# A change to a kernel

A Trainium2 kernel in Tile. Each change is traced through the code before it is run; then its result is given, and at the end why.

## The inputs

From the reference program:

~~~python
D_MODEL = 1024
BATCH = 1
SEQ = 512
DEPTH = 4
N_MIXERS = 4
EPS = 1e-6
CONV_WIDTH = 1024
CONV_K = 3
FOX_HEADS = 8
FOX_HEAD_DIM = 128
FOX_WIDTH = FOX_HEADS * FOX_HEAD_DIM
Q_BLOCK = 128
GDN_HEADS = 8
GDN_HEAD_DIM = 128
GDN_WIDTH = GDN_HEADS * GDN_HEAD_DIM
GDN_CONV_K = 4
GDN_CHUNK = 64
SWA_HEADS = 16
SWA_KV_HEADS = 4
SWA_GROUP = SWA_HEADS // SWA_KV_HEADS
SWA_HEAD_DIM = 64
SWA_WIDTH = SWA_HEADS * SWA_HEAD_DIM
SWA_KV_WIDTH = SWA_KV_HEADS * SWA_HEAD_DIM
WINDOW = 128
ROPE_THETA = 10000.0
N_CONV_LAYERS = (DEPTH + 3) // 4
N_FOX_LAYERS = (DEPTH + 2) // 4
N_GDN_LAYERS = (DEPTH + 1) // 4
N_SWA_LAYERS = DEPTH // 4
DEPTH_2 = 1
N_MEM = 256
SB_HEADS = 8
SB_HEAD_DIM = 64
SB_WIDTH = SB_HEADS * SB_HEAD_DIM
ML_HEADS = 4
ML_HEAD_DIM = 128
ML_WIDTH = ML_HEADS * ML_HEAD_DIM
ML_CONV = 4
ML_CHUNK = 128
XA_HEADS = 4
XA_HEAD_DIM = 128
XA_WIDTH = XA_HEADS * XA_HEAD_DIM
N_BRANCH = 3
D_FF = 2816
FF_CONV = 3
IN_TOTAL = sum(IN_SIZES)
_drawn_inputs = setup_inputs
def setup_inputs(seed=0):
    out = dict(first_inputs(seed))
    for name, value in second_inputs(seed + 1).items():
        if name != "x":
            out[name + "_2"] = value
    return out
def setup_inputs(seed=0):
    import zlib
    import numpy as np
    out = dict(_drawn_inputs(seed))
    spreads = {}
    factors = {'swa_sinks': 8.0,
     'g_mix_2': 4.313,
     'ml_conv_b_2': 64.0,
     'ml_b_i_2': 200.0,
     'ml_g_out_2': 34.358,
     'g_mem_2': 8.0,
     'xa_g_q_2': 8.0,
     'xa_g_k_2': 8.0,
     'g_ffn_2': 13.55,
     'ff_conv_b_2': 27.482}
    for name, (base, spread) in spreads.items():
        noise = np.random.default_rng([zlib.crc32(name.encode()), seed]).standard_normal(out[name].shape)
        drawn = base * np.exp(spread * noise) if base else spread * noise
        out[name] = __import__('jax').numpy.asarray(drawn.astype(out[name].dtype))
    for name, factor in factors.items():
        out[name] = (out[name] * factor).astype(out[name].dtype)
    return out
~~~

## The kernel

This version passes the check below. Parts that the changes do not touch are left out, as marked.

~~~python
import math
from collections import OrderedDict
from contextlib import ExitStack, contextmanager
import numpy as np
import concourse.bass as bass
from concourse import mybir
F32 = mybir.dt.float32
F32R = mybir.dt.float32r
BF16 = mybir.dt.bfloat16
I32 = mybir.dt.int32
AF = mybir.ActivationFunctionType
ALU = mybir.AluOpType
AX = mybir.AxisListType
PSUM = bass.MemoryType.PSUM
DRAM = bass.MemoryType.DRAM
P = 128
S = 512
D = 1024
NK = 8
NT = 4
EPS = 1e-6
NEG = -1e30
NW = 3
def fm_units(w, order):
    kk, n = w.shape
    u = w.reshape(kk // P, P, n // P, P).transpose(2, 1, 0, 3)
    u = u.reshape(n // P, P, kk)
    return u[np.asarray(order)]
def tm_units(w):
    kk, n = w.shape
    u = w.reshape(kk // 256, 2, P, n // 512, 512).transpose(3, 0, 2, 1, 4)
    return u.reshape(-1, P, 1024)
def small_units(w):
    kk, n = w.shape
    return w.reshape(kk // P, P, n).transpose(1, 0, 2).reshape(P, -1)
def head_rows(v):
    v = np.asarray(v)
    return np.tile(v, P // v.shape[0]).reshape(P, 1)
def cols_of(v):
    return np.asarray(v).reshape(-1, P).T
def rep_of(v):
    v = np.asarray(v).reshape(1, -1)
    return np.broadcast_to(v, (P, v.shape[1]))
def pack(inp):
# ... lines 45 to 131 left out
    cons = {
        "c": OrderedDict(
            ident=np.eye(P),
            ones=np.ones((P, P)),
            freq=np.tile(inv, (P, 1)),
# ... lines 137 to 167 left out
class Stream:
    def __init__(self, kb, look=NW - 1):
        self.kb, self.look = kb, look
        self.plan, self.ready, self.pos, self.done = [], [], 0, 0
        self.slot, self.unit = 0, None
    def add(self, src, n, base=0):
        for i in range(n):
            self.plan.append(src if n == 1 else src[base + i])
    def fetch(self):
        kb, nc = self.kb, self.kb.nc
        i = self.done
        self.done += 1
        n = self.plan[i].shape[-1]
        raw = kb.wp.tile([P, 1024], F32, tag="raw", name=f"raw{i}", bufs=3)[:, :n]
        nc.sync.dma_start(raw, self.plan[i])
        hi = kb.wp.tile([P, 1024], F32R, tag="whi", name=f"whi{i}", bufs=NW)[:, :n]
        lo = kb.wp.tile([P, 1024], F32R, tag="wlo", name=f"wlo{i}", bufs=NW)[:, :n]
        nc.scalar.copy(hi, raw)
        nc.vector.tensor_sub(lo, raw, hi.bitcast(F32))
        self.ready.append((hi, lo))
    def tile(self):
        if self.slot % 8 == 0:
            self.unit = self.next()
        c = slice(self.slot % 8 * P, (self.slot % 8 + 1) * P)
        self.slot += 1
        return self.unit[0][:, c], self.unit[1][:, c]
    def next(self):
        while self.done < min(self.pos + 1 + self.look, len(self.plan)):
            self.fetch()
        r = self.ready[self.pos]
        self.ready[self.pos] = None
        self.pos += 1
        return r
class KB:
    def __init__(self, ctx, tc, aps, off, coff):
        self.ctx, self.tc, self.nc, self.aps = ctx, tc, tc.nc, aps
        self.off, self.coff = off, coff
        pool = lambda *a, **k: ctx.enter_context(tc.tile_pool(*a, **k))
# ... lines 206 to 212 left out
        self.stage = ("pa", 4)
        nc = self.nc
        a = aps["cols"]
        self.cols = self.cp.tile([P, a.shape[1]], F32, name="cols")
# ... lines 217 to 221 left out
        self.nhalf = self.cp.tile([P, 16], F32, name="nhalf")
# ... lines 223 to 225 left out
        self.identb = self.cp.tile([P, P], BF16, name="identb")
        nc.vector.tensor_copy(self.identb, self.ident)
    def load_cons(self, grp, pool):
        a = self.aps[grp]
        t = pool.tile([P, -(-a.shape[1] // 16) * 16], F32, name=f"cons_{grp}")[:, :a.shape[1]]
        self.nc.gpsimd.dma_start(t, a)
        self.cons[grp] = t
    def col(self, key, j=None):
        o, n = self.off[key]
        return self.cols[:, o:o + n] if j is None else self.cols[:, o + j:o + j + 1]
    def con(self, key):
        grp, o, n = self.coff[key]
        return self.cons[grp][:, o:o + n]
    def n(self, s):
        self.uid += 1
        return f"{s}{self.uid}"
    @contextmanager
    def scope(self, cons=None, banks=5):
        old = self.lp, self.sp, self.pa, self.stage
        with ExitStack() as c:
            self.stage = ("pa", banks)
            if banks:
                self.pa = c.enter_context(self.tc.tile_pool(name=self.n("pa"), bufs=banks, space=PSUM))
            self.lp = c.enter_context(self.tc.tile_pool(name=self.n("lp"), bufs=2))
            self.sp = c.enter_context(self.tc.tile_pool(name=self.n("sp"), bufs=4))
            if cons:
                self.load_cons(cons, self.lp)
            yield
        self.lp, self.sp, self.pa, self.stage = old
    def big(self, name, dt=F32, bufs=2, shape=None):
        shape = list(shape or [P, S])
        if len(shape) > 2 or shape[1] % 16 == 0:
            return self.lp.tile(shape, dt, tag=name, name=self.n(name), bufs=bufs)
        n = shape[1]
        return self.lp.tile([shape[0], -(-n // 16) * 16], dt, tag=name, name=self.n(name), bufs=bufs)[:, :n]
    def glob(self, name, dt=F32, bufs=1):
        return self.ap.tile([P, S], dt, tag=name, name=self.n(name), bufs=bufs)
    def small(self, shape, name, bufs=4, dt=F32):
        return self.sp.tile(shape, dt, tag=name, name=self.n(name), bufs=bufs)
    def acc(self, name="pj"):
        return self.pj.tile([P, S], F32, tag="pj", name=self.n(name))
    def att(self, name="pa"):
        tag, bufs = self.stage
        return self.pa.tile([P, S], F32, tag=tag, name=self.n(name), bufs=bufs)
    def mm3(self, out, a, b, start, stop):
        nc = self.nc
        (ah, al), (bh, bl) = a, b
        nc.tensor.matmul(out, ah, bh, start=start, stop=False)
        nc.tensor.matmul(out, ah, bl, start=False, stop=False)
        self.last = nc.tensor.matmul(out, al, bh, start=False, stop=stop)
    def split(self, src, name, scale=None, bufs=8, new=None):
        nc = self.nc
        new = new or self.big
        hi = new(name + "h", F32R, bufs)
        lo = new(name + "l", F32R, bufs)
        if scale is None:
            nc.scalar.copy(hi, src)
            nc.vector.tensor_sub(lo, src, hi.bitcast(F32))
        else:
            nc.scalar.activation(hi, src, AF.Copy, scale=scale)
            nc.vector.scalar_tensor_tensor(lo, src, scale, hi.bitcast(F32), ALU.mult, ALU.subtract)
        return hi, lo
    def fm(self, h, nk=NK):
        wh, wl = self.W.next()
        ps = self.acc()
        for k in range(nk):
            c = slice(k * P, (k + 1) * P)
            self.mm3(ps, (wh[:, c], wl[:, c]), h[k], k == 0, k == nk - 1)
        return ps
    def fm_tiles(self, h):
        ps = self.acc()
        for k in range(len(h)):
            self.mm3(ps, self.W.tile(), h[k], k == 0, k == len(h) - 1)
        return ps
    def tm(self, h, nt=NT):
        ps = [self.acc() for _ in range(min(nt, 3))]
# ... lines 302 to 312 left out
    def norm_begin(self):
        self.h, self.sq = [], None
    def norm_chunk(self, x, gain):
        nc = self.nc
        self.h.append(self.split(x, "h", gain, new=self.glob))
        if self.sq is None:
            self.sq = s = self.glob("sqa")
        else:
            s = self.glob("sq")
        nc.scalar.activation(s, x, AF.Square)
        if s is self.sq:
            pass
        else:
            nc.vector.tensor_add(self.sq, self.sq, s)
    def rstd_col(self, sq, n, scale=None, nt=NT):
        nc = self.nc
        ps = self.att("ms")
        for t in range(nt):
            nc.tensor.matmul(ps[:, t:t + 1], sq[:, t * P:(t + 1) * P], self.ones[:, 0:1], start=True, stop=True)
        m = self.gs.tile([P, NT], F32, tag="ms", name=self.n("ms"))
# ... lines 333 to 338 left out
        rc = self.gs.tile([P, 16], F32, tag="rcol", name=self.n("rcol"), bufs=3)[:, :NT]
        nc.gpsimd.tensor_tensor(rc[:, :nt], m[:, :nt], self.nhalf[:, :nt], ALU.pow)
        return rc
    def col_bcast(self, rc, name):
        nc = self.nc
        dg = self.glob("sq")
        for t in range(NT):
            nc.vector.tensor_scalar_mul(dg[:, t * P:(t + 1) * P], self.ident, rc[:, t:t + 1])
        ps = self.att("bc")
        nc.tensor.matmul(ps, self.ones, dg, start=True, stop=True)
        b = self.glob(name)
        nc.scalar.copy(b, ps)
        return b
    def norm_end(self):
        self.rc = self.rstd_col(self.sq, D)
        self.rb = self.col_bcast(self.rc, "rb")
    def silu_z(self, bufs=3):
        nc = self.nc
        zps = self.fm(self.h)
        z = self.big("z", bufs=bufs)
        nc.vector.tensor_mul(z, zps, self.rb)
        nc.scalar.activation(z, z, AF.Silu)
        return z
    def silu_z_tanh(self, bufs=3):
        nc = self.nc
        zps = self.fm(self.h)
        z = self.big("z", bufs=bufs)
        nc.vector.scalar_tensor_tensor(z, zps, 0.5, self.rb, ALU.mult, ALU.mult)
        t = self.big("zt", bufs=2)
        nc.scalar.activation(t, z, AF.Tanh)
        nc.vector.scalar_tensor_tensor(z, t, 1.0, z, ALU.add, ALU.mult)
        return z
    def gate(self, y, z, col=None):
        nc = self.nc
        gg = self.big("gg", bufs=1)
        if col is None:
            nc.vector.tensor_mul(gg, y, z)
        else:
            nc.vector.scalar_tensor_tensor(gg, y, col, z, ALU.mult, ALU.mult)
        return self.split(gg, "g")
    def load_x(self, k):
        x = self.glob("x", bufs=3)
        self.nc.sync.dma_start(x, self.x[k])
        return x
    def out_proj(self, g, gain, scale=None):
        nc = self.nc
        self.norm_begin()
        new = [None] * NK
        for m in range(NK):
            x = self.load_x(m)
            if scale is not None:
                nc.vector.scalar_tensor_tensor(x, x, self.col("nwf", m), scale, ALU.mult, ALU.mult)
            ps = self.fm_tiles(g)
            nc.vector.tensor_add(x, ps, x)
            if gain is None:
                nc.sync.dma_start(self.aps["out"][m], x)
                continue
            new[m] = self.dp.tile([P, S], F32, name=self.n("xd"), tag="xd", bufs=16)
            nc.sync.dma_start(new[m], x)
            if gain == "nwf":
                self.norm_chunk_final(x, m)
            else:
                self.norm_chunk(x, self.col(gain, m))
        self.x = new
# ... lines 403 to 429 left out
    def bcast_rows(self, rows, n, name):
        nc = self.nc
        d = self.dp.tile([n, S], F32, name=self.n(name))
        nc.gpsimd.dma_start(d, rows)
        def get(r, bufs=2):
            b = self.big(name, bufs=bufs)
            nc.sync.dma_start(b, d[r:r + 1, :].to_broadcast([P, S]))
            return b
        return get
    def small_fm(self, n, h):
        hi, lo = self.W.next()
        ps = self.acc()
        for k in range(NK):
            c = slice(k * n, (k + 1) * n)
            self.mm3(ps[:n, :], (hi[:, c], lo[:, c]), h[k], k == 0, k == NK - 1)
        return ps
    def fox_layer(self):
# ... lines 447 to 449 left out
        H = 8
# ... lines 451 to 455 left out
        def values(half):
            ps = self.tm(h)
            for t in range(NT):
                v[half][t] = self.big("v", bufs=8)
                nc.scalar.activation(v[half][t], ps[t], AF.Copy, scale=rc[:, t:t + 1])
# ... lines 461 to 471 left out
        for hd in range(H):
# ... lines 473 to 481 left out
            for i in range(NT):
                n = (i + 1) * P
                ps = self.att("s")
                if i:
                    self.mm3(ps[:, :n], (qs[0][:, i * P:n], qs[1][:, i * P:n]), (ks[0][:, :n], ks[1][:, :n]), True, True)
                else:
                    nc.tensor.matmul(ps[:, :n], q[:, i * P:n], k[:, :n], start=True, stop=True)
                nc.tensor.matmul(ps[:, i * P:n], self.identb, causb, start=False, stop=True, skip_group_check=True)
                sb = self.big(f"s{i}", shape=[P, n])
                nc.vector.tensor_tensor_reduce(sb[:, :n], ps[:, :n], bias[:, :n], 1.0, -3e38, ALU.add, ALU.max, mx[:, i:i + 1])
                sx.append(sb)
            nm = self.small([P, NT], "nm")
            nc.vector.tensor_scalar_mul(nm, mx, -1.0)
            sm = self.small([P, NT], "sm")
            for i in range(NT):
                n = (i + 1) * P
                nc.scalar.activation(sx[i][:, :n], sx[i][:, :n], AF.Exp, bias=nm[:, i:i + 1], accum_out=sm[:, i:i + 1])
            ri = self.small([P, NT], "ri")
            nc.vector.reciprocal(ri, sm)
            for i in range(NT):
                n = (i + 1) * P
                nc.vector.tensor_scalar_mul(sx[i][:, :n], sx[i][:, :n], ri[:, i:i + 1])
            pts = []
            for kb in range(NT):
                ps = self.att("pt")
                for i in range(kb, NT):
                    nc.tensor.transpose(ps[:, i * P:(i + 1) * P], sx[i][:, kb * P:(kb + 1) * P], self.ident)
                pt = self.big(f"pt{kb}", shape=[P, S - kb * P])
                nc.scalar.copy(pt, ps[:, kb * P:])
                pts.append(pt)
            ops = self.att("o")
            for kb in range(NT):
                vv = v[hd // 4][kb][:, (hd % 4) * P:(hd % 4 + 1) * P]
                nc.tensor.matmul(ops[:, kb * P:], vv, pts[kb], start=kb == 0, stop=True, skip_group_check=True)
            g.append(self.gate(ops, z))
        self.out_proj(g, "nw2")
    def neg_log_sigmoid(self, x, n):
        nc = self.nc
        a = self.big("la", bufs=1)
        nc.scalar.activation(a[:n], x[:n], AF.Abs)
        nc.scalar.preload_act_table_set("natural_log_exp_and_others")
        nc.scalar.activation(a[:n], a[:n], AF.Exp, scale=-1.0)
        nc.scalar.activation(a[:n], a[:n], AF.Ln, bias=1.0)
        nc.vector.tensor_scalar_min(x[:n], x[:n], 0.0)
        nc.vector.tensor_sub(a[:n], a[:n], x[:n])
        return a
    def conv_taps(self, u, key, j, n, name="y", bias=None, bufs=2):
        nc = self.nc
        y = self.big(name, bufs=bufs)
        if bias is None:
            nc.vector.tensor_scalar_mul(y, u[:, 0:S], self.col(f"{key}0", j))
        else:
            nc.vector.tensor_scalar(y, u[:, 0:S], self.col(f"{key}0", j), bias, ALU.mult, ALU.add)
        for t in range(1, n):
            nc.vector.scalar_tensor_tensor(y, u[:, t:t + S], self.col(f"{key}{t}", j), y, ALU.mult, ALU.add)
        return y
    def t4(self, src, name, dst=None):
        ps = self.att(name)
        for t in range(NT):
            c = slice(t * P, (t + 1) * P)
            self.nc.tensor.transpose(ps[:, c], src[:, c], self.ident)
        return ps
    def sumsq4(self, ps, name, tmp="sqs"):
        nc = self.nc
        s = self.big(tmp, bufs=1)
        nc.scalar.activation(s, ps, AF.Square)
        r = self.small([P, NT], name)
        nc.vector.tensor_reduce(r, s.rearrange("p (t d) -> p t d", t=NT), AX.X, ALU.add)
        return r
    def rsqrt_small(self, r, scale, eps, name, n=NT):
        nc = self.nc
        m = self.small([P, n], name + "m")
        nc.vector.tensor_scalar(m, r, scale, eps, ALU.mult, ALU.add)
        o = self.small([P, n], name)
        nc.gpsimd.tensor_tensor(o, m, self.nhalf[:, :n], ALU.pow)
        return o
    def gdn_layer(self):
        nc = self.nc
        self.stage = ("pa", 2)
        self.norm_end()
        h, rb, rc = self.h, self.rb, self.rc
        H = 8
        self.stage = ("pa", 2)
        bps = self.small_fm(40, h)
        rows = self.big("E", shape=[40, S])
# ... lines 567 to 571 left out
        A = slice(32, 40)
# ... lines 573 to 583 left out
        for t in range(NT):
            c = slice(t * P, (t + 1) * P)
            nc.vector.tensor_tensor_scan(rows[A, c], self.ones[A], lb[A, c], 0.0, ALU.mult, ALU.add)
        Gb = self.bcast_rows(rows[A], H, "Gb")
# ... lines 588 to 603 left out
        for u in us:
            nc.gpsimd.memset(u[:, 0:3], 0.0)
        blk = [slice(t * P, (t + 1) * P) for t in range(NT)]
        os_, g, NZ = [], [], 2
        def conv_silu(i, hd):
            ps = self.fm(h)
            u = us[(3 * hd + i) % 2]
            nc.vector.tensor_mul(u[:, 3:], ps, rb)
            y = self.conv_taps(u, "gw", i * 8 + hd, 4, f"y{i}", bufs=3)
            nc.scalar.activation(y, y, AF.Silu)
            return y, u[:, 3:]
        late = []
        def finish():
            on, z = late.pop()
            old, self.stage = self.stage, ("pc", 1)
            with self.tc.issue_after(self.last.ins):
                ot = self.t4(on, "ot")
            if z is not None:
                g.append(self.gate(ot, z, self.col("gon")))
            else:
                o = self.big("o", bufs=NZ)
                nc.scalar.activation(o, ot, AF.Copy, scale=self.col("gon"))
                os_.append(o)
            self.stage = old
        for hd in range(H):
            self.stage = ("pa", 2)
            G = Gb(hd, 2)
            dc, dT = self.big("dc", bufs=3), self.big("dT", bufs=3)
# ... lines 632 to 657 left out
            for t in range(NT):
                nc.tensor.matmul(kk[:, blk[t]], knT[:, blk[t]], knT[:, blk[t]], start=True, stop=True)
            for t in range(NT):
                c = blk[t]
                nc.vector.scalar_tensor_tensor(dc[:, c], kk[:, c], nb[:, t, hd:hd + 1], dc[:, c], ALU.mult, ALU.mult)
            X = self.block_inverses(dc)
            nc.gpsimd.tensor_mul(v4(kn)[:, :NT - 1], v4(kn)[:, :NT - 1], kd[:, :NT - 1].unsqueeze(2).to_broadcast([P, NT - 1, P]))
            vT, _ = conv_silu(2, hd)
            vps = self.t4(vT, "vt")
            bv = vT
            for t in range(NT):
# ... lines 669 to 673 left out
            for t in range(NT):
                nc.tensor.matmul(kq[:, blk[t]], knT[:, blk[t]], qT[:, blk[t]], start=True, stop=True)
            At = dT
            nc.vector.tensor_mul(At, kq, dT)
            qd = qT
            nc.gpsimd.tensor_mul(qd, qT, G)
            z = self.silu_z(2) if hd < H - NZ else None
            self.stage = ("pb", 1)
            with self.tc.issue_after(self.last.ins):
                E = self.unit_inverse_T(dc, X)
            self.stage = ("po", 1)
            ops = self.att("o")
            self.stage = ("pc", 1)
            so = self.small([P, NT], "sso", 2)
            Sx = None
            for t in range(NT):
# ... lines 690 to 692 left out
                else:
                    ks = self.att("ks")
                    nc.tensor.matmul(ks[:, :P], knT[:, c], Sx, start=True, stop=True)
                    rr = self.small([P, P], "r", 2)
                    nc.vector.scalar_tensor_tensor(rr, ks[:, :P], nbe[:, t, hd:hd + 1], bv[:, c], ALU.mult, ALU.add)
                vn_ps = self.att("vn")
                nc.tensor.matmul(vn_ps[:, :P], E[:, c], rr, start=True, stop=True)
                vn = self.small([P, P], "vn", 2)
                nc.scalar.copy(vn, vn_ps[:, :P])
                if t < NT - 1:
                    ds_ps = self.att("ds")
                    nc.tensor.matmul(ds_ps[:, :P], kn[:, c], vn, start=True, stop=True)
                    Sn = self.small([P, P], "S", 2)
                    if t == 0:
# ... lines 707 to 709 left out
                if t > 0:
                    nc.tensor.matmul(ops[:, c], qd[:, c], Sx, start=True, stop=False)
                nc.tensor.matmul(ops[:, c], At[:, c], vn, start=t == 0, stop=True)
                jk = self.small([P, P], "jk", 1)
                nc.scalar.activation(jk, ops[:, c], AF.Square, accum_out=so[:, t:t + 1])
                if t < NT - 1:
                    Sx = Sn
# ... lines 717 to 721 left out
            for t in range(NT):
                nc.scalar.activation(on[:, blk[t]], ops[:, blk[t]], AF.Copy, scale=ro[:, t:t + 1])
            late.append((on, z))
        finish()
        self.stage = ("pa", 2)
        for o in os_:
            g.append(self.gate(o, self.silu_z(2)))
        self.out_proj(g, "nw3")
    def sumsq_fm(self, src, s):
        nc = self.nc
        nc.scalar.activation(s, src, AF.Square)
        ps = self.att("ss")
        for t in range(NT):
            nc.tensor.matmul(ps[:, t:t + 1], s[:, t * P:(t + 1) * P], self.ones[:, 0:1], start=True, stop=True)
        return ps[:, :NT]
    def block_inverses(self, N):
        nc = self.nc
        B = 16
        v4 = lambda a: a.rearrange("p (t d) -> p t d", t=NT)
        d1 = self.small([P, NT, 2, B], "d1", 1)
        for r in range(4):
            c = slice(32 * r, 32 * r + 32)
            nc.scalar.copy(d1[c].rearrange("p t a b -> p t (a b)"), v4(N)[c, :, c])
        half = self.con("half").rearrange("p (a b) -> p a b", a=2).unsqueeze(1).to_broadcast([P, NT, 2, B])
# ... lines 746 to 748 left out
        dd = self.dp.tile([P, NT * B], F32, name=self.n("dd"), tag="dd", bufs=2)
# ... lines 750 to 753 left out
        X = self.small([P, NT, B], "X", 2)
        nc.gpsimd.tensor_copy(X, self.con("e16").unsqueeze(1).to_broadcast([P, NT, B]))
        tmp = self.small([P, NT, B], "tmp", 2)
        for j in range(B - 1):
            n = B - 1 - j
            for a in (slice(0, 2), slice(2, 4)):
                nc.vector.tensor_mul(tmp[:, a, :n], lb[:, j + 1:, a, j].rearrange("p i t -> p t i"), X[:, a, j:j + 1].to_broadcast([P, 2, n]))
            for a in (slice(0, 2), slice(2, 4)):
                nc.vector.tensor_add(X[:, a, j + 1:], X[:, a, j + 1:], tmp[:, a, :n])
        return X
    def unit_inverse_T(self, N, X):
# ... lines 765 to 768 left out
        for s in (16, 32, 64):
            X2 = self.big("E", shape=[P, NT, P]) if s == 64 else self.small([P, NT, 2 * s], f"X{2 * s}", 1)
            nc.gpsimd.tensor_scalar_mul(X2[:, :, :s], X, self.con(f"even{s}"))
            if s == 16:
# ... lines 773 to 781 left out
                for t in range(NT):
                    nc.tensor.matmul(zp[:, t * s:(t + 1) * s], off[:, t * P:(t + 1) * P], X[:, t], start=True, stop=True)
                nc.scalar.copy(z, zp[:, :NT * s])
                ep = self.att("e")
                for t in range(NT):
                    nc.tensor.matmul(ep[:, t * s:(t + 1) * s], Dm[:, t * P:(t + 1) * P], z[:, t * s:(t + 1) * s], start=True, stop=True)
                ev = ep[:, :NT * s].rearrange("p (t c) -> p t c", t=NT)
                nc.vector.scalar_tensor_tensor(X2[:, :, s:], X, self.con(f"odd{s}"), ev, ALU.mult, ALU.add)
            else:
                nc.scalar.activation(X2[:, :, s:], X, AF.Copy, scale=self.con(f"odd{s}"))
                dz = self.att("dz")
                Dz = self.small([P, S], "Dm", 1)
                rows = [(slice(r, r + s), slice(r, r + 2 * s)) for r in range(0, P, 2 * s)]
                w = NT * s
                for lo, pair in rows:
                    for t in range(NT):
                        c = slice(t * s, (t + 1) * s)
                        nc.tensor.matmul(dz[lo, c], X[pair, t], self.ident[pair, lo], start=True, stop=True)
                        c = slice(w + t * s, w + (t + 1) * s)
                        nc.tensor.matmul(dz[lo, c], N[pair, t * P + lo.start:t * P + lo.stop], X2[pair, t, s:], start=True, stop=True)
                    nc.scalar.copy(Dz[lo, :2 * w], dz[lo, :2 * w])
                ep = self.att("e")
                for lo, pair in rows:
                    for t in range(NT):
                        c = slice(t * s, (t + 1) * s)
                        nc.tensor.matmul(ep[lo, c], Dz[lo, c], Dz[lo, w + t * s:w + (t + 1) * s], start=True, stop=True)
                    nc.scalar.copy(X2[lo, :, s:], ep[lo, :w].rearrange("p (t c) -> p t c", t=NT))
            X = X2
        return X.rearrange("p t c -> p (t c)")
    def rope_tables(self):
        nc = self.nc
        with ExitStack() as c:
            tp = c.enter_context(self.tc.tile_pool(name="rope", bufs=1))
            pi = tp.tile([P, NT], I32, name="pos_i")
            nc.gpsimd.dma_start(pi, self.aps["pos"])
            pf = tp.tile([P, NT], F32, name="pos_f")
            nc.vector.tensor_copy(pf, pi)
            ang = tp.tile([P, NT, 32], F32, name="ang")
            for t in range(NT):
                nc.vector.tensor_scalar_mul(ang[:, t], self.con("freq"), pf[:, t:t + 1])
            c1, c2 = 6.28125, 0.0019350051879882812
            c3 = 2 * math.pi - c1 - c2
            big = 1.5 * 2.0 ** 23
            for name, quarter in (("sin", 0.0), ("cos", 0.25)):
                k = tp.tile([P, NT, 32], F32, name=f"k_{name}")
                r = self.cp.tile([P, NT, 32], F32, name=f"rope_{name}")
                nc.vector.tensor_scalar(k, ang, 1.0 / (2 * math.pi), quarter, ALU.mult, ALU.add)
                nc.vector.tensor_scalar_add(k, k, big)
                nc.vector.tensor_scalar_add(k, k, -big)
                nc.vector.scalar_tensor_tensor(r, k, -c1, ang, ALU.mult, ALU.add)
                nc.vector.scalar_tensor_tensor(r, k, -c2, r, ALU.mult, ALU.add)
                nc.vector.scalar_tensor_tensor(r, k, -c3, r, ALU.mult, ALU.add)
                if quarter:
                    nc.vector.tensor_scalar_add(r, r, math.pi / 2)
                nc.vector.tensor_scalar(r, r, 3.1415925, -3.1415925, ALU.min, ALU.max)
                nc.scalar.activation(r, r, AF.Sin)
                setattr(self, "rope_" + name, r)
    def swa_layer(self):
        nc = self.nc
        self.stage = ("s", 3)
        self.norm_end()
        h, rb, rc = self.h, self.rb, self.rc
        cr, sr = self.small([P, NT, 64], "cr", 1), self.small([P, NT, 64], "sr", 1)
        for t in range(NT):
            col = rc[:, t:t + 1]
            nc.vector.tensor_scalar_mul(cr[:, t, :32], self.rope_cos[:, t], col)
            nc.vector.tensor_scalar_mul(sr[:, t, 32:], self.rope_sin[:, t], col)
        nc.vector.tensor_copy(cr[:, :, 32:], cr[:, :, :32])
        nc.vector.tensor_scalar_mul(sr[:, :, :32], sr[:, :, 32:], -1.0)
        def rope(ps, t, n, outs):
            p3 = ps.rearrange("p (n d) -> p n d", n=n)
            a, b = self.big("ra", F32, 1, [P, n, 64]), self.big("rb", F32, 1, [P, n, 64])
            bc = lambda v: v.unsqueeze(1).to_broadcast([P, n, v.shape[1]])
            nc.vector.tensor_mul(a, p3, bc(cr[:, t]))
            nc.vector.tensor_mul(b[:, :, :32], p3[:, :, 32:], bc(sr[:, t, :32]))
            nc.vector.tensor_mul(b[:, :, 32:], p3[:, :, :32], bc(sr[:, t, 32:]))
            for o in outs:
                nc.vector.tensor_add(o, a, b)
        vt, kt = [], []
        ps = self.tm(h)
        for t in range(NT):
            k2 = self.big("s", bufs=8, shape=[P, 4, 2, 64])
            rope(ps[t][:, :256], t, 4, [k2[:, :, 0], k2[:, :, 1]])
            kt.append(k2)
            v = self.big("vtm", bufs=4, shape=[P, 256])
            nc.scalar.activation(v, ps[t][:, 256:], AF.Copy, scale=rc[:, t:t + 1])
            vt.append(v)
        kT, qT = [], []
        for g in range(4):
            ps = self.att("kT")
            for t in range(NT):
                nc.tensor.transpose(ps[:, t * P:(t + 1) * P], kt[t][:, g].rearrange("p a d -> p (a d)"), self.ident)
            k = self.big("kT", bufs=4)
            nc.scalar.copy(k, ps)
            kT.append(k)
        for half in range(2):
            ps = self.tm(h)
            qt = []
            for t in range(NT):
                q = self.big("pt", bufs=4)
                rope(ps[t], t, 8, [q.rearrange("p (n d) -> p n d", n=8)])
                qt.append(q)
            for j in range(4):
                ps = self.att("qT")
                for t in range(NT):
                    nc.tensor.transpose(ps[:, t * P:(t + 1) * P], qt[t][:, j * P:(j + 1) * P], self.ident)
                q = self.big("qT", bufs=8)
                nc.scalar.activation(q, ps, AF.Copy, scale=0.125)
                qT.append(q)
        band = self.con("band")
        sink = self.col("sink")
        g = []
        for p in range(8):
            z = self.silu_z_tanh()
            q, k, kv = qT[p], kT[p // 2], p // 2
            mx, sm = self.small([P, NT, 2], "mx", 2), self.small([P, NT, 2], "sm", 2)
            sx = []
            for n in range(NT):
                lo = P if n == 0 else 0
                self.stage = ("s", 3)
                ps = self.att("s")
                sb = self.big("s", bufs=8, shape=[P, 2, 256])
                for j in range(2):
                    r = slice(64 * j, 64 * j + 64)
                    o = ps[:, 256 * j + lo:256 * j + 256]
                    nc.tensor.matmul(o, q[r, n * P:(n + 1) * P], k[r, (n - 1) * P + lo:(n + 1) * P], start=True, stop=True)
                    nc.vector.tensor_tensor_reduce(sb[:, j, lo:], o, band[:, lo:], 1.0, -3e38, ALU.add, ALU.max, mx[:, n, j:j + 1])
                sx.append(sb)
            sk = sink[:, 2 * p:2 * p + 2].unsqueeze(1).to_broadcast([P, NT, 2])
            nm, es = self.small([P, NT, 2], "nm", 2), self.small([P, NT, 2], "es", 2)
            nc.vector.tensor_tensor(mx, mx, sk, ALU.max)
            nc.vector.tensor_sub(es, sk, mx)
            nc.vector.tensor_scalar_mul(nm, mx, -1.0)
            nc.scalar.activation(es, es, AF.Exp)
            for n in range(NT):
                lo = P if n == 0 else 0
                for j in range(2):
                    nc.scalar.activation(sx[n][:, j, lo:], sx[n][:, j, lo:], AF.Exp, bias=nm[:, n, j:j + 1], accum_out=sm[:, n, j:j + 1])
            nc.vector.tensor_add(sm, sm, es)
            ri = self.small([P, NT, 2], "ri", 2)
            nc.vector.reciprocal(ri, sm)
            self.stage = ("o", 1)
            ops = self.att("o")
            for n in range(NT):
                lo = P if n == 0 else 0
                nc.vector.tensor_mul(sx[n][:, :, lo:], sx[n][:, :, lo:], ri[:, n].unsqueeze(2).to_broadcast([P, 2, 256 - lo]))
            for m in range(NT):
                ne = min(2, NT - m)
                self.stage = ("pt", 1)
                ps = self.att("pt")
                for j in range(2):
                    for e in range(ne):
                        c = slice((2 * j + e) * P, (2 * j + e + 1) * P)
                        nc.tensor.transpose(ps[:, c], sx[m + e][:, j, (1 - e) * P:(2 - e) * P], self.ident)
                pt = self.big("pt", bufs=4, shape=[P, 2, 2, P])
                nc.scalar.copy(pt[:, :, :ne], ps.rearrange("p (j e q) -> p j e q", j=2, e=2)[:, :, :ne])
                for j in range(2):
                    nc.tensor.matmul(ops[64 * j:64 * j + 64, m * P:(m + ne) * P], vt[m][:, kv * 64:kv * 64 + 64], pt[:, j, :ne].rearrange("p e q -> p (e q)"),
                                     start=m == 0, stop=True, skip_group_check=True)
            g.append(self.gate(ops, z))
        self.mem_split(self.mp)
        self.out_proj(g, "nwf")
    def norm_chunk_final(self, x, m):
        nc = self.nc
        if m == 0:
            self.gg = self.cp.tile([P, 32], F32, name="gg_mix")[:, :NK]
            nc.vector.tensor_mul(self.gg, self.col("nwf"), self.col("gmix"))
            self.sq2 = None
        self.norm_chunk(x, self.gg[:, m:m + 1])
        s = self.glob("sqb") if self.sq2 is None else self.glob("sq")
        nc.scalar.activation(s, x, AF.Square, scale=self.col("nwf", m))
        if self.sq2 is None:
            self.sq2 = s
        else:
            e = nc.vector if m == NK - 1 else nc.gpsimd
            e.tensor_add(self.sq2, self.sq2, s)
    def norm_end_final(self):
        nc = self.nc
        r1 = self.rstd_col(self.sq, D)
        r2 = self.rstd_col(self.sq2, D, r1)
        rc = self.gs.tile([P, 16], F32, tag="rcol", name=self.n("rcol"), bufs=3)[:, :NT]
        nc.vector.tensor_mul(rc, r1, r2)
        self.rc = rc
        self.rb = self.col_bcast(rc, "rb")
        self.rb1 = self.col_bcast(r1, "sqb")
    def mem_split(self, pool):
        nc = self.nc
        hi, lo = pool.tile([P, NK, 256], F32R, name="mem_hi"), pool.tile([P, NK, 256], F32R, name="mem_lo")
        self.mem_sq = ss = pool.tile([P, 256], F32, name="mem_sq")
        self.mem = [(hi[:, k], lo[:, k]) for k in range(NK)]
        for j in range(0, NK, 2):
            raw = self.glob("x", bufs=3)
            nc.gpsimd.dma_start(raw, self.aps["memT"][:, j:j + 2].rearrange("p k m -> p (k m)"))
            sq = self.glob("sq")
            nc.scalar.activation(sq, raw, AF.Square)
            for i in range(2):
                r, q, c = raw[:, i * 256:(i + 1) * 256], sq[:, i * 256:(i + 1) * 256], self.col("gmem", j + i)
                nc.scalar.activation(hi[:, j + i], r, AF.Copy, scale=c)
                nc.vector.scalar_tensor_tensor(lo[:, j + i], r, c, hi[:, j + i].bitcast(F32), ALU.mult, ALU.subtract)
                if j + i:
                    nc.vector.tensor_add(ss, ss, q)
                else:
                    nc.vector.tensor_copy(ss, q)
    def xa_memory(self):
# ... lines 986 to 988 left out
        with self.scope(banks=2):
# ... lines 990 to 994 left out
            for t in range(2):
# ... lines 996 to 1002 left out
                for j in range(4):
                    c = slice(j * P, (j + 1) * P)
                    nc.scalar.activation(kn[:, c], ps[t][:, c], AF.Copy, scale=rk[:, j:j + 1])
                kt = self.t4(kn, "kt")
# ... lines 1007 to 1010 left out
    def xa_heads(self):
        nc = self.nc
        out = []
        with self.scope():
            for hd in range(4):
# ... lines 1016 to 1019 left out
                nc.scalar.activation(sq, q, AF.Square)
                self.stage = ("m", 1)
                ms = self.att("ms")
                for t in range(NT):
                    nc.tensor.matmul(ms[:, t:t + 1], sq[:, t * P:(t + 1) * P], self.ones[:, 0:1], start=True, stop=True)
                rq = self.rsqrt_small(ms[:, :NT], 1.0 / P, EPS, "rq")
                nc.vector.tensor_scalar_mul(rq, rq, 1.0 / math.sqrt(P))
                mx, sm = self.small([P, NT], "mx", 2), self.small([P, NT], "sm", 2)
                self.stage = ("s", 3)
                ss = []
                for a in range(2):
                    s = self.att("s")
                    for t in (2 * a, 2 * a + 1):
                        nc.tensor.matmul(s[:, (t % 2) * 256:(t % 2 + 1) * 256], q[:, t * P:(t + 1) * P], self.kTm[:, hd], start=True, stop=True)
                    nc.vector.tensor_reduce(mx[:, 2 * a:2 * a + 2], s.rearrange("p (t m) -> p t m", t=2), AX.X, ALU.max)
                    ss.append(s)
                nb = self.small([P, NT], "nb", 2)
                nc.vector.scalar_tensor_tensor(nb, mx, -1.0, rq, ALU.mult, ALU.mult)
                pr = self.big("p", F32, 2, [P, NT, 256])
                for t in range(NT):
# ... lines 1040 to 1042 left out
                for t in range(NT):
                    nc.vector.tensor_scalar_mul(pr[:, t], pr[:, t], ri[:, t:t + 1])
                self.stage = ("pt", 1)
                pts = []
                for mb in range(2):
                    ps = self.att("pt")
                    for t in range(NT):
                        nc.tensor.transpose(ps[:, t * P:(t + 1) * P], pr[:, t, mb * P:(mb + 1) * P], self.ident)
                    pt = self.big(f"pt{mb}")
                    nc.scalar.copy(pt, ps)
                    pts.append(pt)
                self.stage = ("m", 1)
                o = self.att("o")
                for mb in range(2):
                    nc.tensor.matmul(o, self.vm[mb][:, hd * P:(hd + 1) * P], pts[mb], start=mb == 0, stop=mb == 1)
                y = self.yp.tile([P, S], F32, tag="y", name=self.n("y"), bufs=12)
                nc.scalar.copy(y, o)
                out.append(y)
        return out
    def ml_heads(self):
# ... lines 1063 to 1065 left out
        H = 4
        with self.scope():
            self.stage = ("s", 3)
            ps = self.small_fm(36, h)
            A, F = slice(0, 4), slice(32, 36)
# ... lines 1071 to 1086 left out
            M = self.big("M", bufs=1, shape=[4, S])
            zero = self.small([P, 1], "zero", 1)
            nc.gpsimd.memset(zero, 0.0)
            nc.vector.tensor_tensor_scan(M, rows[A], zero[A].to_broadcast([4, S]), 0.0, ALU.max, ALU.max)
            nc.vector.tensor_sub(rows[F], nB, M)
            nc.vector.tensor_scalar_mul(M, M, -1.0)
# ... lines 1093 to 1114 left out
            for hd in range(H):
# ... lines 1116 to 1135 left out
                for b in range(NT):
# ... lines 1137 to 1140 left out
                    if w > P:
                        nc.scalar.activation(dd[:, P:], nM[:, (b + 1) * P:], AF.Exp, bias=a)
                    self.stage = ("s", 3)
                    ps = self.att("s")
                    nc.tensor.matmul(ps[:, :w], k[:, b * P:(b + 1) * P], q[:, b * P:], start=True, stop=True)
                    nc.vector.scalar_tensor_tensor(dd, ps[:, :w], 0.25 / math.sqrt(128), dd, ALU.mult, ALU.mult)
                    ws.append(dd)
                hn = self.big("hn", bufs=1)
                for a in range(2):
                    self.stage = ("n", 1)
                    ps = self.att("num")
                    p3 = ps[:, :258].rearrange("p (t d) -> p t d", t=2)
# ... lines 1153 to 1156 left out
                    nc.scalar.activation(den, p3[:, :, 128], AF.Abs)
                    nc.vector.tensor_tensor(den, den, guard[:, 2 * a:2 * a + 2, hd], ALU.max)
                    rd = self.small([P, 2], "rd", 2)
                    nc.vector.reciprocal(rd, den)
# ... lines 1161 to 1168 left out
                    for t in range(2):
                        nc.scalar.activation(hn[:, (2 * a + t) * P:(2 * a + t + 1) * P], p3[:, t, :128], AF.Copy, scale=r[:, t:t + 1])
                self.stage = ("ht", 1)
                ht = self.t4(hn, "ht")
                nc.vector.tensor_scalar(og, og, 1.0, gcol[:, hd:hd + 1], ALU.add, ALU.mult)
                y = self.yp.tile([P, S], F32, tag="y", name=self.n("y"), bufs=12)
# ... lines 1175 to 1177 left out
    def sb_heads(self):
# ... lines 1179 to 1181 left out
        with self.scope():
            self.stage = ("z", 4)
            maskb = self.big("maskb", BF16, 1, [P, P])
            nc.vector.tensor_copy(maskb, self.con("striT4"))
# ... lines 1186 to 1196 left out
            for p in range(4):
# ... lines 1198 to 1200 left out
                nc.vector.tensor_mul(k, kps, rb)
                qs, ks = self.split(q, "q", bufs=1), self.split(k, "k", bufs=1)
                self.stage = ("o", 1)
                ops = self.att("o")
                sps = [[None] * NT for _ in range(2)]
                for b in reversed(range(NT)):
                    w = S - b * P
                    wts = []
                    for j in range(2):
                        r = slice(64 * j, 64 * j + 64)
                        self.stage = ("z", 4)
                        z = self.att("z")
                        if b < 3:
                            self.mm3(z[:, :w], [x[r, b * P:(b + 1) * P] for x in ks], [x[r, b * P:] for x in qs], True, True)
                        else:
                            nc.tensor.matmul(z[:, :w], k[r, b * P:(b + 1) * P], q[r, b * P:], start=True, stop=True)
                        e = self.big("e", bufs=4, shape=[P, w])
                        first = nc.scalar.activation(e, z[:, :w], AF.Abs)
# ... lines 1219 to 1222 left out
                        nc.scalar.activation(e, e, AF.Ln, bias=1.0)
                        nc.vector.scalar_tensor_tensor(e, z[:, :w], 0.0, e, ALU.max, ALU.add)
                        nc.vector.tensor_mul(e[:, :P], e[:, :P], self.con("stri014"))
                        hi, lo = self.big(f"sh{b}", F32R, 2, [P, w]), self.big(f"sl{b}", F32R, 2, [P, w])
                        nc.scalar.copy(hi, e)
                        nc.vector.tensor_sub(lo, e, hi.bitcast(F32))
                        sps[j][b] = (hi, lo)
                        for c in reversed(range(b, NT)):
                            u = ntri if c == b else nones
                            for part in sps[j][c]:
                                nc.tensor.matmul(z[:, (c - b) * P:w], u, part, start=False, stop=True, skip_group_check=True)
                        nc.tensor.matmul(z[:, :P], self.identb, maskb, start=False, stop=True, skip_group_check=True)
                        wt = self.big(f"w{b}", shape=[P, w])
                        nc.scalar.activation(wt, z[:, :w], AF.Exp)
                        wts.append(wt)
                    for j in range(2):
                        c = slice(p * P + 64 * j, p * P + 64 * j + 64)
                        nc.tensor.matmul(ops[64 * j:64 * j + 64, b * P:], v[b][:, c], wts[j], start=b == NT - 1, stop=True, skip_group_check=True)
                y = self.yp.tile([P, S], F32, tag="y", name=self.n("y"), bufs=12)
                nc.scalar.copy(y, ops)
                out.append(y)
        return out
    def mix_layer(self):
        nc = self.nc
        with self.scope("c4", banks=0):
            self.yp = self.lp
            self.xa_memory()
            with self.scope(banks=1):
                self.norm_end_final()
            ys = [None] * 3
            ys[2] = self.xa_heads()
            ys[1] = self.ml_heads()
            ys[0] = self.sb_heads()
            with self.scope(banks=0):
                ysp = [[self.split(y, f"y{i}", bufs=4) for y in yy] for i, yy in enumerate(ys)]
                mg = []
                for m in range(0, NK, 2):
                    gt = []
                    for j in range(2):
                        for b in range(3):
                            ps = self.fm(self.h)
                            t = self.big("gt", bufs=6)
                            nc.vector.tensor_mul(t, ps, self.rb)
                            nc.scalar.activation(t, t, AF.Tanh, scale=0.5)
                            gt.append(t)
                    acc = [self.yp.tile([P, S], F32, tag="y", name=self.n("acc"), bufs=12) for _ in range(2)]
                    for b in range(3):
                        for j in range(2):
                            ps = self.fm_tiles(ysp[b])
                            t = gt[3 * j + b]
                            if b == 0:
                                nc.vector.scalar_tensor_tensor(acc[j], t, 1.0, ps, ALU.add, ALU.mult)
                            else:
                                nc.vector.scalar_tensor_tensor(t, t, 1.0, ps, ALU.add, ALU.mult)
                                nc.gpsimd.tensor_add(acc[j], acc[j], t)
                    mg += acc
            with self.scope(banks=0):
                self.out_proj([self.split(a, "mg", 0.5) for a in mg], "gffn", self.rb1)
    def ffn_layer(self):
        nc = self.nc
        self.norm_end()
        us = [self.big(f"u{i}", F32, 1, [P, S + 2]) for i in range(3)]
        for u in us:
            nc.gpsimd.memset(u[:, 0:2], 0.0)
        g = []
        n = 0
        for j in range(22):
            ys = []
            for i in range(2):
                ps = self.fm(self.h)
                u = us[n % 3]
                n += 1
                nc.vector.tensor_mul(u[:, 2:], ps, self.rb)
                y = self.conv_taps(u, "ffw", i * 22 + j, 3, f"y{i}", self.col("ffb", i * 22 + j))
                ys.append(y)
            nc.scalar.activation(ys[1], ys[1], AF.Silu)
            nc.vector.tensor_mul(ys[0], ys[0], ys[1])
            def at(name, dt, bufs, n=j % 16):
                if name[-1] == "l":
                    return self.big(name, dt, bufs)
                return self.big(name, dt, bufs, [P, S + 16])[:, n:n + S]
            g.append(self.split(ys[0], "g", bufs=22, new=at))
        self.out_proj(g, None)
def build(tc, aps, off, coff, layers=range(6)):
    with ExitStack() as ctx:
        kb = KB(ctx, tc, aps, off, coff)
        nc = tc.nc
        W = kb.W
        plan = [[("w0", 0, 40)], [("w1", 0, 4), ("w1f", 0, 1), ("w1", 4, 36)], [("w2f", 0, 1), ("w2", 0, 40)], [("w3", 0, 28)],
                [("w4m", 0, 8), ("w4", 0, 4), ("w4f", 0, 1), ("w4", 4, 28), ("w5", 0, 44)], [("w6", 0, 66)]]
        for i, units in enumerate(plan):
            if i in layers:
                for n, at, k in units:
                    W.add(aps[n], k, at)
        kb.x = [aps["xT"][k] for k in range(NK)]
        kb.norm_begin()
        for k in range(NK):
            if k in (0, 2, 4):
                W.fetch()
            x = kb.load_x(k)
            if layers[0] == 4:
                kb.norm_chunk_final(x, k)
            else:
                kb.norm_chunk(x, kb.col(f"nw{layers[0]}" if layers[0] < 4 else "gffn", k))
        fns = [kb.conv_layer, kb.fox_layer, kb.gdn_layer, kb.swa_layer]
        for i in range(4):
            if i in layers:
                if i == 3:
                    kb.mp = ctx.enter_context(tc.tile_pool(name="mp", bufs=1))
                with kb.scope(f"c{i}" if i else None):
                    fns[i]()
            if i == 0:
                kb.rope_tables()
        if 4 in layers:
            if 3 not in layers:
                kb.mp = ctx.enter_context(tc.tile_pool(name="mp", bufs=1))
                kb.mem_split(kb.mp)
            kb.mix_layer()
        if 5 in layers:
            with kb.scope():
                kb.ffn_layer()
        else:
            for k in range(NK):
                nc.sync.dma_start(aps["out"][k], kb.x[k])
def kernel(**inputs):
# ... lines 1348 to 1353 left out
    for k, v in arrays.items():
        aps[k] = nc.dram_tensor(f"in_{k}_dram", v.shape, mybir.dt.from_np(v.dtype), kind="ExternalInput").ap()
    aps["out"] = nc.dram_tensor("out_0_dram", (NK, P, S), F32, kind="ExternalOutput").ap()
# ... lines 1357 to 1362 left out
~~~

## The check

Each version is built for the chip and then run in the instruction-level simulator with its race detector on. The run must end, and the outputs must be finite and agree with the reference within bounds. A version can fail by a data race, a semaphore race, a deadlock, NaN or inf, wrong values, a read of memory that it has not written, or a refusal by the build. The simulator fills memory that was never written with NaN and refuses most reads of bytes that still belong to an earlier tile. Tile gives a tile its slot at its first write; tiles of one tag take their slots in the order in which the code first writes them, while other ready work may be reordered; a deadlock over slots is found when the kernel is built.

## Change 1, to the kernel above

~~~diff
--- before.py
+++ after.py
@@ -838,7 +838,7 @@
                 setattr(self, "rope_" + name, r)
     def swa_layer(self):
         nc = self.nc
-        self.stage = ("s", 3)
+        self.stage = ("s", 4)
         self.norm_end()
         h, rb, rc = self.h, self.rb, self.rc
         cr, sr = self.small([P, NT, 64], "cr", 1), self.small([P, NT, 64], "sr", 1)
@@ -896,17 +896,22 @@
             q, k, kv = qT[p], kT[p // 2], p // 2
             mx, sm = self.small([P, NT, 2], "mx", 2), self.small([P, NT, 2], "sm", 2)
             sx = []
-            for n in range(NT):
-                lo = P if n == 0 else 0
-                self.stage = ("s", 3)
-                ps = self.att("s")
-                sb = self.big("s", bufs=8, shape=[P, 2, 256])
-                for j in range(2):
-                    r = slice(64 * j, 64 * j + 64)
-                    o = ps[:, 256 * j + lo:256 * j + 256]
-                    nc.tensor.matmul(o, q[r, n * P:(n + 1) * P], k[r, (n - 1) * P + lo:(n + 1) * P], start=True, stop=True)
-                    nc.vector.tensor_tensor_reduce(sb[:, j, lo:], o, band[:, lo:], 1.0, -3e38, ALU.add, ALU.max, mx[:, n, j:j + 1])
-                sx.append(sb)
+            for n0 in (0, 2):
+                self.stage = ("s", 4)
+                pair = [self.att("s") for _ in range(2)]
+                for n in (n0, n0 + 1):
+                    lo = P if n == 0 else 0
+                    for j in range(2):
+                        r = slice(64 * j, 64 * j + 64)
+                        c = (n - n0) * 256
+                        nc.tensor.matmul(pair[j][:, c + lo:c + 256], q[r, n * P:(n + 1) * P], k[r, (n - 1) * P + lo:(n + 1) * P], start=True, stop=True)
+                for n in (n0, n0 + 1):
+                    lo = P if n == 0 else 0
+                    sb = self.big("s", bufs=8, shape=[P, 2, 256])
+                    for j in range(2):
+                        c = (n - n0) * 256
+                        nc.vector.tensor_tensor_reduce(sb[:, j, lo:], pair[j][:, c + lo:c + 256], band[:, lo:], 1.0, -3e38, ALU.add, ALU.max, mx[:, n, j:j + 1])
+                    sx.append(sb)
             sk = sink[:, 2 * p:2 * p + 2].unsqueeze(1).to_broadcast([P, NT, 2])
             nm, es = self.small([P, NT, 2], "nm", 2), self.small([P, NT, 2], "es", 2)
             nc.vector.tensor_tensor(mx, mx, sk, ALU.max)
@@ -925,9 +930,10 @@
             for n in range(NT):
                 lo = P if n == 0 else 0
                 nc.vector.tensor_mul(sx[n][:, :, lo:], sx[n][:, :, lo:], ri[:, n].unsqueeze(2).to_broadcast([P, 2, 256 - lo]))
+            pts = []
             for m in range(NT):
                 ne = min(2, NT - m)
-                self.stage = ("pt", 1)
+                self.stage = ("s", 4)
                 ps = self.att("pt")
                 for j in range(2):
                     for e in range(ne):
@@ -935,9 +941,14 @@
                         nc.tensor.transpose(ps[:, c], sx[m + e][:, j, (1 - e) * P:(2 - e) * P], self.ident)
                 pt = self.big("pt", bufs=4, shape=[P, 2, 2, P])
                 nc.scalar.copy(pt[:, :, :ne], ps.rearrange("p (j e q) -> p j e q", j=2, e=2)[:, :, :ne])
-                for j in range(2):
-                    nc.tensor.matmul(ops[64 * j:64 * j + 64, m * P:(m + ne) * P], vt[m][:, kv * 64:kv * 64 + 64], pt[:, j, :ne].rearrange("p e q -> p (e q)"),
-                                     start=m == 0, stop=True, skip_group_check=True)
+                pts.append(pt)
+                if m % 2 == 0:
+                    continue
+                for i in (m - 1, m):
+                    ne = min(2, NT - i)
+                    for j in range(2):
+                        nc.tensor.matmul(ops[64 * j:64 * j + 64, i * P:(i + ne) * P], vt[i][:, kv * 64:kv * 64 + 64], pts[i][:, j, :ne].rearrange("p e q -> p (e q)"),
+                                         start=i == 0, stop=True, skip_group_check=True)
             g.append(self.gate(ops, z))
         self.mem_split(self.mp)
         self.out_proj(g, "nwf")
@@ -1297,11 +1308,7 @@
                 ys.append(y)
             nc.scalar.activation(ys[1], ys[1], AF.Silu)
             nc.vector.tensor_mul(ys[0], ys[0], ys[1])
-            def at(name, dt, bufs, n=j % 16):
-                if name[-1] == "l":
-                    return self.big(name, dt, bufs)
-                return self.big(name, dt, bufs, [P, S + 16])[:, n:n + S]
-            g.append(self.split(ys[0], "g", bufs=22, new=at))
+            g.append(self.split(ys[0], "g", bufs=22))
         self.out_proj(g, None)
 def build(tc, aps, off, coff, layers=range(6)):
     with ExitStack() as ctx:
~~~

### Trace

1. Hunks in order.
 - a) `swa_layer` opens with `self.stage = ("s", 4)` instead of `("s", 3)`. This is PSUM tag "s" of pool `pa`, used by `norm_end` and by the kT and qT transposes.
 - b) The score loop now runs over `n0 in (0, 2)` with `pair`, two "s" banks. Head j goes to `pair[j]` and block n to columns `(n - n0) * 256`. Four matmuls come first, then four `tensor_tensor_reduce`.
 - c) The probability transposes draw their bank from `("s", 4)` instead of `("pt", 1)`, and a list `pts` is made.
 - d) The value matmuls for m-1 and m are issued together on odd m, reading `pts[i]`.
 - e) In `ffn_layer` the helper `at` goes, and `split(ys[0], "g", bufs=22)` uses `self.big`.

2. PSUM banks. The layer runs under `kb.scope(f"c{i}" ...)`, whose default is `banks=5`. A `[P, S]` F32 tile is 512 × 4 = 2048 bytes, one bank. The old tags were s 3, pt 1 and o 1, which is 5. The new tags are s 4 and o 1, again 5. Does any `att` in this layer still name "pt" or 3? In the new text the stages set are `("s", 4)` at the top, `("s", 4)` in the score loop, `("o", 1)` before `ops`, and `("s", 4)` in the m loop. `silu_z_tanh` uses `acc`, a different pool, and so does `tm` for three of its tiles; its fourth is an `att` under the stage `("s", 4)`. No sixth bank is requested, and one tag never carries two values of bufs.

3. Score matmuls, p=0, n0=0.
 - n=0: lo=128, c=0. The output is `pair[j][:, 128:256]`. The keys are `(n - 1) * P + lo` = 0 to 128, so 128 columns on both sides.
 - n=1: lo=0, c=256. The output is `pair[j][:, 256:512]` with keys 0:256.
 - n0=2, n=2: output 0:256, keys 128:384.
 - n0=2, n=3: output 256:512, keys 256:512.
 The stationary operand `q[r, n * P:(n + 1) * P]` gives 128 output partitions. Widths agree and nothing leaves the bank.

4. Each of these has `start=True`, and two land in one bank. Does the second destroy the first? The Trainium skill's PSUM page says that such a matmul clears the written bits of the bank but leaves the data. No matmul accumulates onto the n0 block afterwards, so its numbers remain for the reduce.

5. Row tiles. With r = 0:64 and 64:128 the two heads use different row halves of the array. The PSUM page warns that different row tiles must not write one bank at once, and Tile gives two TensorE writes queue order only. Here j=0 always writes `pair[0]` and j=1 always writes `pair[1]`. They are two live tiles, hence two banks. Within `pair[0]`, n0 and n0+1 use the same row half. The hazard could return through slot reuse, when a slot that held `pair[1]` later holds a row-0 tile. Between them stand the vector reads of the old tile, which its release depends on, so the old matmuls have finished by then.

6. Vector reads against TensorE writes of the same bank. All writes to `pair[0]` precede, in the code, `pair[j][:, c + lo:c + 256]` being read. Tile orders same-bank accesses by two engines, so the reduce for n0 waits for the n0+1 matmul as well. The next matmul into that slot belongs to a new tile and waits for release. The ranges read, 128:256 and 256:512 for n0=0, are the ranges written; columns 0:128 of the first pair stay unread.

7. The reduce itself has `pair[j]` from PSUM, `band[:, lo:]` from SBUF, output `sb[:, j, lo:]` in SBUF, and `mx[:, n, j:j + 1]` as accumulator. There is one PSUM tensor input, which is legal. Widths for n=0 are 128, 128 and 128. All eight entries of `mx` are written over n=0..3, j=0..1, before `tensor_tensor(mx, mx, sk, ALU.max)`. `sx` receives blocks in the order 0, 1, 2, 3, so later indexing holds. The "s" SBUF tiles keep bufs=8 and the order of first writes.

8. Can the four "s" slots jam? Take them as s0..s3. First pair: s0, s1. Second pair: s2, s3. Transpose banks for m=0..3 take s0..s3 once the reduces have read them. The first writes follow the code order: `pair[0]` by (n0, j=0), then `pair[1]` by (n0, j=1). Freeing the pairs needs DVE output into `sb`, whose eight slots hold this p's four blocks and the preceding ones. Those earlier ones are freed by transposes issued earlier. A transpose bank is freed by the `scalar.copy` into `pt`. No holder waits on a later tile of the same tag, so no cycle forms.

9. Transposes. For m=0, ne=2: e=0 reads `sx[0][:, j, 128:256]` and e=1 reads `sx[1][:, j, 0:128]`. The unwritten left half of `sx[0]` is not touched. For m=2: `sx[2]` right half and `sx[3]` left half. For m=3, ne=1: columns 0:128 and 256:384 are written, and the copy takes `[:, :, :ne]`, exactly those.

10. Delayed value matmuls. On m=0 the loop continues. On m=1 it runs i=0 and i=1; on m=3 it runs i=2 and i=3. `ne` is recomputed per i (2, 2, 2, 1) and reset at the next m, so reuse of the name does no harm. Does a held `pt` get overwritten? The SBUF tag "pt" has bufs=4; at most two tiles wait, and a slot is released only after its last reader. While waiting for `pts[0]`, `pts[1]` gets another slot, so the hold cannot stall itself.

11. Accumulation in `ops`. i=0 starts both halves, partitions 0:64 and 64:128, over columns 0:256. These are different quadrants, so each start clears only its own bits. i=1 covers 128:384: it adds on 128:256 and overwrites on 256:384, where the bits are clear. i=2 covers 256:512: it adds, then overwrites 384:512. i=3 adds to 384:512. The order per column is the old one, and `gate(ops, z)` comes after all eight. The contraction uses all 128 rows, so only the column tile differs between j=0 and j=1; that is permitted in one bank.

12. `ffn_layer`. `split` calls `new(name + "h", F32R, bufs)`, and `big(name, dt, bufs)` takes these in that order. Shape `[P, 512]` replaces a 528-wide tile sliced at `n:n + S`, so "gh" shrinks by 64 bytes per buffer. All 22 pairs stay live for `out_proj`, and 22 buffers exist for each of "gh" and "gl". `fm_tiles` slices `h[k]` whole, with no reliance on the offset. `at` has no other caller in the printed lines.

13. Other readers of the changed state. `mem_split` and `out_proj` use `glob`, `acc` and `dp`; `norm_chunk_final` uses `glob` and `split`. None calls `att`, so the trailing stage `("s", 4)` matters to nobody before `scope` restores it. Part of `rstd_col` is left out, though its printed `att("ms")` needs one bank of the tag.

14. Weighing. No fault was found. The riskiest new access is the pair of row-tiled score matmuls going out back to back; it is closed by `pair[j][:, c + lo:c + 256]`, which gives each row half its own bank. The held `pts` come next, closed by bufs=4. The expectation is that the version builds, runs clean and returns the same numbers.

Verdict before the run: it passes the check (chance of passing: 94 in 100).

### Result

The version passed the check. It also gave the right result on a Trainium2 chip.

## Why change 1 passed

A near version failed with a data race:

~~~text
PsumBankConflict: PSUM bank conflict (core 0): PE WRITE(s1352_8636) and the earlier PE WRITE(s1352_8636) both use PSUM bank 4, partitions 0-31, and nothing orders them: the earlier instruction is PE instruction #4325 and engine PE is only synchronized with PE instructions through #4317. PSUM collision: two Tensor Engine matmuls from different row tiles (stationary operands at SBUF partitions 0 and 64, tiling mode 64x128) write the same PSUM bank quadrant (partitions 0-127 and 0-127) without ordering. The PE array runs different row tiles of one tiling mode concurrently; on trn2 this is NRT error 1004 (PSUM_COLLISION) at 4 or more fp32 columns per matmul and silently wrong sums at 1-2 columns [cut]
~~~

From that version to this one:

~~~diff
--- before.py
+++ after.py
@@ -839,5 +839,5 @@
     def swa_layer(self):
         nc = self.nc
-        self.stage = ("s", 3)
+        self.stage = ("s", 4)
         self.norm_end()
         h, rb, rc = self.h, self.rb, self.rc
@@ -898,17 +898,18 @@
             sx = []
             for n0 in (0, 2):
-                self.stage = ("s", 3)
-                pair = [(n, self.att("s")) for n in (n0, n0 + 1)]
-                for n, ps in pair:
+                self.stage = ("s", 4)
+                pair = [self.att("s") for _ in range(2)]
+                for n in (n0, n0 + 1):
                     lo = P if n == 0 else 0
                     for j in range(2):
                         r = slice(64 * j, 64 * j + 64)
-                        nc.tensor.matmul(ps[:, 256 * j + lo:256 * j + 256], q[r, n * P:(n + 1) * P], k[r, (n - 1) * P + lo:(n + 1) * P], start=True, stop=True)
-                for n, ps in pair:
+                        c = (n - n0) * 256
+                        nc.tensor.matmul(pair[j][:, c + lo:c + 256], q[r, n * P:(n + 1) * P], k[r, (n - 1) * P + lo:(n + 1) * P], start=True, stop=True)
+                for n in (n0, n0 + 1):
                     lo = P if n == 0 else 0
                     sb = self.big("s", bufs=8, shape=[P, 2, 256])
                     for j in range(2):
-                        o = ps[:, 256 * j + lo:256 * j + 256]
-                        nc.vector.tensor_tensor_reduce(sb[:, j, lo:], o, band[:, lo:], 1.0, -3e38, ALU.add, ALU.max, mx[:, n, j:j + 1])
+                        c = (n - n0) * 256
+                        nc.vector.tensor_tensor_reduce(sb[:, j, lo:], pair[j][:, c + lo:c + 256], band[:, lo:], 1.0, -3e38, ALU.add, ALU.max, mx[:, n, j:j + 1])
                     sx.append(sb)
             sk = sink[:, 2 * p:2 * p + 2].unsqueeze(1).to_broadcast([P, NT, 2])
@@ -933,5 +934,5 @@
             for m in range(NT):
                 ne = min(2, NT - m)
-                self.stage = ("pt", 1)
+                self.stage = ("s", 4)
                 ps = self.att("pt")
                 for j in range(2):
~~~

The score matmuls were the likeliest place to break. For j=0 the operands start at partition 0 and for j=1 at 64, so the two heads use different row tiles. The rule, stated in the message and on the Trainium skill's PSUM page, is that different row tiles must not write one bank quadrant at once. Program order on TensorE does not prevent it.

In the near version `for n, ps in pair` sent both heads to one tile, at `ps[:, 256 * j + lo:256 * j + 256]`, and no read stood between them. The message names stationary operands at partitions 0 and 64, tiling mode 64x128, bank 4, the same write name `s1352_8636` twice, and PE synchronized only through #4317 while the earlier write is #4325. The pair is likely the j=0 and j=1 matmuls of one `ps`; the message gives no source line.

Here `pair[j][:, c + lo:c + 256]` gives each head its own bank, and n0 and n0+1 share a bank only within one row half. Slot reuse passes through a read of the old tile by another engine: `tensor_tensor_reduce`, `scalar.copy` or, for the qT banks that the first pairs may reuse, `scalar.activation`. In the kernel before the change both heads also shared `ps`, but the j=0 reduce of that bank stood before the j=1 matmul, which had to wait for it.

The trace in hindsight. The forecast was right. Step 5 decided it: it named the row-tile hazard, placed head 0 and head 1 in two live tiles, and followed slot reuse. The recount agrees: 4 + 1 = 5 banks, key ranges 0:128, 0:256, 128:384 and 256:512, and 16 × 4 = 64 bytes less per "gh" buffer. The pass settles, for the simulator and the build, the doubts of steps 8 and 10 about slots and held `pts`, and step 11's accumulation order. The chip run separately gave right results. Step 13 touches `rstd_col`, partly left out, and says so.

To carry over. When a change issues matmuls with 64-row operands back to back, removing the reads that stood between them, check that operands starting at partitions 0 and 64 write different PSUM banks or bank quadrants, or are otherwise ordered, since TensorE queue order does not keep row tiles apart.
